# A change to a kernel

A Trainium2 kernel in raw Bass. Each change is traced through the code before it is run; then its result is given, and at the end why.

## The inputs

From the reference program:

~~~python
D_MODEL = 1024
BATCH = 1
SEQ = 256
DEPTH = 1
HEAD_DIM = 64
Q_BLOCK = 128
EPS = 1e-6
NEG = -1e30
FORCE_SCORE = 1e4
SB_HEADS = 8
SB_W = SB_HEADS * HEAD_DIM
NSA_HEADS = 8
NSA_GROUPS = 2
NSA_HPG = NSA_HEADS // NSA_GROUPS
NSA_W = NSA_HEADS * HEAD_DIM
NSA_KV_W = NSA_GROUPS * HEAD_DIM
CMP_LEN = 32
CMP_STRIDE = 16
SEL_BLOCK = 64
SEL_TOPN = 4
WINDOW = 256
HGRN_HEADS = 4
HGRN_DK = 128
HGRN_DV = 128
HGRN_K_W = HGRN_HEADS * HGRN_DK
HGRN_V_W = HGRN_HEADS * HGRN_DV
HGRN_CHUNK = 64
N_BRANCH = 3
IN_SPLITS = (SB_W, SB_W, SB_W, NSA_W, 6 * NSA_KV_W, 3 * NSA_HEADS, HGRN_K_W, HGRN_K_W, HGRN_V_W, HGRN_V_W, N_BRANCH * D_MODEL)
IN_WIDTH = sum(IN_SPLITS)
PEER_HEADS = 8
PEER_NKEYS = 128
PEER_EXPERTS = PEER_NKEYS * PEER_NKEYS
PEER_TOPK = 16
PEER_QDIM = 128
PEER_TOK_CHUNK = 128
DEPTH_2 = 2
N_A_LAYERS = DEPTH_2 // 2
N_B_LAYERS = DEPTH_2 - N_A_LAYERS
D_FF = 256 * ((8 * D_MODEL // 3 + 255) // 256)
CONV_WIDTH = 3
N_HEADS = D_MODEL // (2 * HEAD_DIM)
def setup_inputs(seed=0):
    out = dict(first_inputs(seed))
    for name, value in second_inputs(seed + 1).items():
        if name != "x":
            out[name + "_2"] = value
    return out
def setup_inputs(seed=0):
    import zlib
    import numpy as np
    out = dict(_drawn_inputs(seed))
    spreads = {}
    factors = {'norm_mix': 3.025,
     'norm_ffn': 15.169,
     'hgrn_norm': 6.316,
     'g_kv_2': 3.285,
     'g_subln_2': 50.901,
     'nsa_cmp_pe': 5.588}
    for name, (base, spread) in spreads.items():
        noise = np.random.default_rng([zlib.crc32(name.encode()), seed]).standard_normal(out[name].shape)
        drawn = base * np.exp(spread * noise) if base else spread * noise
        out[name] = jnp.asarray(drawn.astype(out[name].dtype))
    for name, factor in factors.items():
        out[name] = (out[name] * factor).astype(out[name].dtype)
    return out
~~~

## The kernel

This version passes the check below. Parts that the changes do not touch are left out, as marked.

~~~python
from contextlib import ExitStack
import concourse.bass as bass
import concourse.mybir as mybir
import numpy as np
F32, F32R = mybir.dt.float32, mybir.dt.float32r
U32 = mybir.dt.uint32
ALU = mybir.AluOpType
ACT = mybir.ActivationFunctionType
AX = mybir.AxisListType
P = 128
T, D = 256, 1024
TT = T // P
KD = D // P
# ... lines 14 to 21 left out
KEYS = (slice(0, P), slice(P, BW))
# ... lines 23 to 27 left out
F_FF = 2816
FF_STEPS = F_FF // 256
# ... lines 30 to 36 left out
ROW = 2 * D
# ... lines 38 to 43 left out
def plan_panels():
    plan = []
    def add(name, count, pieces=1, words=PANEL, banks=(0, 1), spare=0):
        for j in range(count):
            b = banks[j % len(banks)] if banks else None
            plan.append((name, pieces, words, b, (b is not None) + spare))
    add("sb", 6)
    add("nsa_q", 2, pieces=4)
    add("nsa_kv", 3)
    add("nsa_gate", 1, words=KD * N_GATES, banks=(1,))
    add("hg", 8, banks=(1,))
    for _ in range(3):
        add("merge", 4, banks=(1, 0))
        add("branch", 2, pieces=2, banks=())
    add("w_out", 4, banks=())
# ... lines 59 to 65 stand in the diff
        add(name, 1, banks=())
    ffn("ffn0")
    add("conv_in", 1, spare=1)
    add("conv_in", 1, banks=(2,))
    add("conv_in", 9, banks=(0, 1, 2))
    add("conv_out", 4, banks=())
    ffn("ffn1")
    add("kv", 1, spare=1)
    add("kv", 4)
    ffn("ffn2")
    add("q", 1, spare=1)
# ... lines 77 to 80 left out
PLAN = plan_panels()
NP = len(PLAN)
# ... lines 83 to 85 left out
BANK = [e[3] for e in PLAN]
WORDS = [e[2] for e in PLAN]
LANDED = [16 * sum(PLAN[q][1] for q in range(p % SLOTS, p + 1, SLOTS)) for p in range(NP)]
EVAC = [sum(e[4] for e in PLAN[:p]) for p in range(NP + 1)]
SPARE = {n: k for k, n in enumerate(["ffn0", "conv_in", "ffn1", "kv", "ffn2", "q", "ffn3"])}
XPOSE = [("mix", 4), ("hg", 2), ("diff", 4)]
XBASE = {n: sum(b for _, b in XPOSE[:k]) for k, (n, _) in enumerate(XPOSE)}
# ... lines 93 to 98 left out
TILE_AT = {n: KD * k for k, n in enumerate(["f0", "conv", "f1", "kv", "f2", "attn", "f3"])}
GAIN = {n: KD * j for n, j in (("f0", 0), ("conv", 2), ("f1", 4), ("f2", 6), ("attn", 8), ("f3", 10))}
CMP_AT = KD * 12
GAIN.update(mix=P, peer=P + KD, kv=P + 2 * KD)
TAPS = P + 3 * KD
GAIN["diff"] = TAPS + CONV_W * KD
KEYS_AT = GAIN["diff"] + 1
assert CMP_AT + CMP_LEN == P
NORMS = [("mix", 2, 1 / D, 1.0), ("hg", 8, 1 / 128, 1.0), ("peer", 2, 1 / D, 1.0), ("final", 2, 1 / D, 1.0),
# ... lines 108 to 111 left out
NIDX = {n: k for k, (n, *_) in enumerate(NORMS)}
HEAD_NORMS = ("hg", "diff")
POSTS = [("p0", "conv"), ("pc", "f1"), ("p1", "kv"), ("p2", "attn"), ("pa", "f3"), ("p3", None)]
POST_AT = {n: k for k, (n, _) in enumerate(POSTS)}
HALF_AT = {after: k for k, (_, after) in enumerate(POSTS) if after}
HALVES = 2
HALVED = ["peer"] + [n for pair in POSTS for n in pair if n]
SUMS = {n: sum(0 if m in HEAD_NORMS else HALVES if m in HALVED else 1 for m, *_ in NORMS[:k + 1]) for k, (n, *_) in enumerate(NORMS)}
SCALE = {n: scale / factor ** 2 for n, _, scale, factor in NORMS}
BIAS = {n: EPS / factor ** 2 for n, _, _, factor in NORMS}
# ... lines 122 to 124 left out
SUM_STEPS = [1 if n in ("pc", "pa") else 3 for n, _ in POSTS]
# ... lines 126 to 131 left out
def build(nc, io):
    ctx = ExitStack()
    with ctx:
        place = {}
        def sb(name, shape, dt=F32):
            place[name] = -(-nc.sbuf_base // 32) * 32
            return ctx.enter_context(nc.sbuf_tensor(name, shape, dt))
        def over(name, shape, at, skip=0, dt=F32):
            return nc.alloc_sbuf_tensor_at(name, shape, dt, offset=place[at] + skip)
        def sem(name):
            return ctx.enter_context(nc.semaphore(name))
        raw = [sb(f"raw{s}", [P, PANEL]) for s in range(SLOTS)]
        hi = [sb(f"hi{s}", [P, PANEL], F32R) for s in range(SLOTS)]
# ... lines 145 to 152 stand in the diff
        al = sb("al", [P, 2, T], F32R)
        ident = sb("ident", [P, P])
        cols = sb("cols", [P, KEYS_AT + PE_KEYS])
        rowbuf = sb("rowbuf", [P, 3, P])
        gb = sb("gb", [P, D])
        minus_half = sb("minus_half", [P, 16])
        slopes = sb("slopes", [P, 8])
        ss = sb("ss", [P, len(NORMS), 16])
        rstd = sb("rstd", [P, len(NORMS), 16])
        iota16 = sb("iota16", [P, PE_K])
        ARENA = 16968
        arena = sb("arena", [P, ARENA])
        top = [0]
        def carve(*shape, at=None, dt=None):
            n = int(np.prod(shape))
            a = top[0] if at is None else at
            top[0] = a + n
            assert top[0] <= ARENA, (top[0], ARENA)
            v = arena[:, a:a + n]
            if dt is not None:
                v = v.bitcast(dt)
            if len(shape) == 2:
                v = v.rearrange("p (a b) -> p a b", a=shape[0])
            if len(shape) == 3:
                v = v.rearrange("p (a b c) -> p a b c", a=shape[0], b=shape[1])
            return v
# ... lines 179 to 187 left out
        sb_u = [carve(BW) for _ in range(2)]
        sb_p = [carve(BW) for _ in range(2)]
        sb_e = [[carve(P + 1), carve(T + 1)] for _ in range(2)]
        sb_a = [carve(BW) for _ in range(2)]
        sb_pt = [carve(3, P) for _ in range(2)]
# ... lines 193 to 196 left out
        cmp_blk = [carve(2, CMP_LEN // 2, N_CMP) for _ in range(2)]
# ... lines 198 to 207 left out
        n_sc = [carve(BW) for _ in range(4)]
        n_pt = [carve(3, P) for _ in range(4)]
# ... lines 210 to 220 left out
        m_t = carve(KD, T, at=mixer_base - CMP_LEN * HD)
        m_tmp = [carve(4, T, at=nsa_base + 4 * T * half) for half in range(2)]
        top[0] = 0
        late = [(FIRST["ffn0"] + j) % SLOTS for j in (1, 2)]
        home = [carve(ROW) for _ in range(6)]
# ... lines 226 to 232 stand in the diff
        q_last = home[4]
        xt = home[5].rearrange("p (k t) -> p k t", k=KD)
        assert len(rows) == PE_K and place["ol"] == place["oh"] + 4 * 3 * PAIRS * T and place["al"] == place["ah"] + 4 * 2 * T
        diag = over("diag", [P, DIAGS, P], "ah")[:, :, :]
        pe_sc = carve(2, PE_HEADS, PE_KEYS)
# ... lines 238 to 250 left out
        idx_now = sb("idx_now", [P, PE_K], U32)
        top[0] = 0
        spare_raw = carve(PANEL)
        spare_hi, spare_lo = (over(f"spare_{w}", [P, PANEL], "arena", 4 * top[0] + 4 * PANEL * j, F32R)[:, :] for j, w in enumerate(("hi", "lo")))
# ... lines 255 to 260 stand in the diff
        lam_in, lam_dot, lam_exp, lam = carve(4, HD), carve(2), carve(2), carve(1)
        stage_base = top[0] = -(-top[0] // 8) * 8
        cv_b, cv_c, cv_z = carve(2, T), carve(2, T), carve(2, T)
        cv_u = carve(2, T + CONV_W - 1)
        cv_tok = [carve(TT, PC) for _ in range(2)]
        top[0] = stage_base
        kvh, kvl = (over(f"kv{w}", [P, KD, T], "arena", 4 * top[0] + 4 * KD * T * j, F32R)[:, :, :] for j, w in enumerate("hl"))
# ... lines 268 to 270 left out
        df_sc = [carve(BW) for _ in range(4)]
        df_pt = [carve(3, P) for _ in range(2)]
        df_k = over("df_k", [P, DIFF_HEADS, T], "oh", 4 * D)[:, :, :]
        df_v = over("df_v", [P, TT, D], "ol", 4 * D)[:, :, :]
        df_o = xn[:, :, :]
        fh, fl = oh[:, 0, 0:2, :], ol[:, 0, 0:2, :]
        yh = oh[:, :, :, :].rearrange("p b k t -> p (b k) t")[:, 0:KD, :]
        yl = ol[:, :, :, :].rearrange("p b k t -> p (b k) t")[:, 0:KD, :]
        PS = ctx.enter_context(nc.psum_tensor("ps", [P, 4, 512], F32))
        ACC = ctx.enter_context(nc.psum_tensor("acc", [P, 4, 512], F32))
        def bank(b):
            return PS[:, b, :] if b < 4 else ACC[:, b - 4, :]
# ... lines 283 to 294 left out
        panel_used = sem("panel_used")
        evacuated = sem("evacuated")
# ... lines 297 to 331 left out
        out_summed, x_added = sem("out_summed"), sem("x_added")
        q_rows, q_turned, xt_ready = sem("q_rows"), sem("q_turned"), sem("xt_ready")
        q_last_ready, q_done, q_copied = sem("q_last_ready"), sem("q_done"), sem("q_copied")
        pe_chain, idx_ready, idx_copied = sem("pe_chain"), sem("idx_ready"), sem("idx_copied")
        row_landed = [sem(f"row_landed{k}") for k in range(PE_K)]
# ... lines 337 to 342 stand in the diff
        df_exp, df_mixed, df_turned, df_pt_ready = sem("df_exp"), sem("df_mixed"), sem("df_turned"), sem("df_pt_ready")
        df_out, df_o_ready = sem("df_out"), sem("df_o_ready")
        def wait(eng, s, value):
            if not isinstance(value, int) or value > 0:
                eng.wait_ge(s, value)
        def along(table, p, m=0, i=0):
            return table[p] + i * (table[p + m] - table[p]) if m else table[p]
# ... lines 350 to 364 left out
        def _(sp):
# ... lines 366 to 376 left out
            for j in range(2):
                wait(sp, lo_done, p - (SLOTS - 1))
                dst = raw[p % SLOTS][:, :].rearrange("p (k q d) -> p k q d", k=KD, q=4)
# ... lines 380 to 412 left out
            sp.dma_start(q_last.rearrange("p (k n) -> p k n", k=KD), rows_1024(io["peer_w_q"][0], 3 * PC)).then_inc(q_last_ready, 16)
            def load_spare(s, src):
# ... lines 415 to 418 left out
                sp.dma_start(spare_raw.rearrange("p (k n) -> p k n", k=KD), src).then_inc(spare_ready, 16)
            def load_ffn(f, s, following):
                l, k = f // 2, f % 2
                gate, up, down = (io[f"w_ffn_{n}_2"][l, k] for n in ("gate", "up", "down"))
# ... lines 423 to 427 left out
                if f == 0:
                    sp.wait_ge(panel_used, p0 - (SLOTS - 1))
                load(p0, column(gate, 0))
                if f == 0:
                    load_spare(s, column(up, 0))
                with sp.Fori(1, FF_STEPS) as i:
                    load(p0 + 1, column(gate, i), 3, i - 1)
                    load(p0 + 2, column(up, i), 3, i - 1)
# ... lines 436 to 438 left out
                load(p0 + 3 * FF_STEPS - 2, down_rows(FF_STEPS - 1))
# ... lines 440 to 472 left out
        def _(pool):
# ... lines 474 to 486 left out
            def norm_tile(name, t):
                k = NIDX[name]
                _, w, scale, factor = NORMS[k]
                c = slice(t * w // TT, (t + 1) * w // TT)
# ... lines 491 to 554 left out
            def gather(n):
                pool.wait_ge(idx_ready, n + 1)
                for r in range(GROUPS):
                    if isinstance(n, int) and r == 0:
                        pool.wait_ge(panel_used, FIRST["peer_q"])
                    if isinstance(n, int) and r == 1:
                        norm_tile("peer", 1)
                    if isinstance(n, int) and r == EARLY:
                        pool.wait_ge(panel_used, FIRST["ffn0"])
# ... lines 564 to 595 left out
            pool.wait_ge(evacuated, EVAC[FIRST["o"]])
# ... lines 597 to 609 left out
        def _(act):
            def split(p, m=0, i=0):
                s = p % SLOTS
                act.wait_ge(raw_ready[s], along(LANDED, p, m, i))
                wait(act, panel_used, p + m * i - (SLOTS - 1))
                nc.scalar.activation(hi[s][:, 0:WORDS[p]], raw[s][:, 0:WORDS[p]], ACT.Copy).then_inc(hi_done, 1)
            def evac(p, out, func=ACT.Copy, scale=1.0, in_=None, m=0, i=0):
                act.wait_ge(panel_used, p + m * i + 1)
                nc.scalar.activation(out, bank(BANK[p]) if in_ is None else in_, func, scale=scale).then_inc(evacuated, 1)
# ... lines 619 to 670 left out
            def step_nsa(p):
# ... lines 672 to 676 left out
                else:
                    k_, v_ = ((n_ksel, n_vsel), (n_kwin, n_vwin))[p - c0 - 1]
                    act.wait_ge(panel_used, p + 1)
                    b = bank(BANK[p])
                    nc.scalar.activation(k_, b[:, 0:T], ACT.Copy)
                    nc.scalar.activation(v_, b[:, T:2 * T].rearrange("p (t n) -> p t n", t=TT), ACT.Copy).then_inc(evacuated, 1)
# ... lines 683 to 704 left out
            evac(g0, gate_rows[0:N_GATES], func=ACT.Sigmoid, in_=bank(BANK[g0])[0:N_GATES, 0:T])
            act.wait_ge(gate_turned, 1)
            nc.scalar.activation(n_gate, bank(BANK[g0])[:, T:T + TT * N_GATES].rearrange("p (t n) -> p t n", t=TT), ACT.Copy).then_inc(gate_ready, 1)
# ... lines 708 to 800 left out
            for p in range(m0 + 4, FIRST["w_out"]):
                split(p + 2)
                if BANK[p] is not None:
# ... lines 804 to 806 left out
            for n, f in enumerate((slice(0, 4), slice(4, 6), slice(6, 8))):
                act.wait_ge(m_added, 3 + n)
                nc.scalar.activation(xh[:, f, :], m_t[:, f, :], ACT.Copy).then_inc(m_hi, 1)
# ... lines 810 to 812 left out
            act.wait_ge(panel_used, FIRST["w_out"])
            nc.scalar.activation(wo_hi, raw[p % SLOTS][:, :], ACT.Copy).then_inc(hi_done, 1 + 4)
            def square_rows(t):
                k = NIDX["peer"]
                for b in range(HALVES):
                    act.wait_ge(x_added, HALVES * t + b + 1)
                    half = slice(b * 512, (b + 1) * 512)
# ... lines 820 to 855 left out
            def weights(n):
                for r in range(GROUPS):
                    own = slice(r * GROUP, (r + 1) * GROUP)
# ... lines 859 to 871 left out
            def turn_tile(name, t, out=xh):
                for g, ks in enumerate(TILE_KS):
                    if name in TURN_AT:
                        act.wait_ge(tile_turned[t], TURN_AT[name] + g + 1)
                    else:
                        act.wait_ge(tile_lo[t], TILE_AT[name] - KD + ks[-1] + 1)
                    for k in ks:
                        c = GAIN[name] + k
                        nc.scalar.activation(out[:, k, t * P:(t + 1) * P], turned_tile(t, k), ACT.Copy, scale=cols[:, c:c + 1]).then_inc(tile_hi[t], 1)
            def split_spare(s):
                act.wait_ge(spare_ready, 16 * (s + 1))
                wait(act, spare_used, s)
                nc.scalar.activation(spare_hi, spare_raw, ACT.Copy).then_inc(spare_hi_done, 1)
# ... lines 885 to 916 stand in the diff
                k, after = NIDX[name], dict(POSTS)[name]
                n = X_AT[name]
                half = [slice(b * 512, (b + 1) * 512) for b in range(HALVES)]
                def square(t, b):
                    act.wait_ge(*sums[t][b])
# ... lines 922 to 952 left out
            def down_sums(name, f):
                return [[(sum_ready, SUM_AT[name] + 1), (sum_ready, SUM_AT[name] + 2)],
                        [(sum_ready, SUM_AT[name] + 3), (panel_used, FIRST[f"ffn{f}"] + 3 * FF_STEPS - 1)]]
            def project_sums(name, stage):
                p = FIRST[stage]
                return [[(panel_used, p + 2), (sum_ready, SUM_AT[name] + 1)], [(panel_used, p + 2), (panel_used, p + 4)]]
# ... lines 959 to 966 left out
            act.wait_ge(panel_used, p0 + 1)
# ... lines 968 to 972 left out
            for w, out in enumerate((cv_b, cv_c)):
                act.wait_ge(tok_turned, w + 1)
                nc.scalar.activation(out.rearrange("p f t -> p (f t)"), bank(w), ACT.Copy).then_inc(evacuated, 1)
# ... lines 976 to 995 left out
            def evac_v(j, b):
                nc.scalar.activation(df_v[:, :, j * PC:(j + 1) * PC], bank(b).rearrange("p (t n) -> p t n", t=TT), ACT.Copy).then_inc(evacuated, 1)
# ... lines 998 to 1000 left out
            act.wait_ge(panel_used, p0 + 1)
# ... lines 1002 to 1007 left out
            act.wait_ge(panel_used, p0 + 2)
# ... lines 1009 to 1011 left out
            act.wait_ge(panel_used, p0 + 3)
# ... lines 1013 to 1023 left out
            nc.scalar.activation(flat_k(1), bank(1), ACT.Copy).then_inc(evacuated, 1)
# ... lines 1025 to 1062 left out
            turn("diff", xh, "diff")
# ... lines 1064 to 1070 left out
        def _(dve):
# ... lines 1072 to 1081 left out
            def square(rows, dump, out):
                return v.scalar_tensor_tensor(out=dump, in0=rows, scalar=1.0, in1=rows, op0=ALU.mult, op1=ALU.mult, accum_out=out)
# ... lines 1084 to 1089 left out
            def turn(name, out_hi, out_lo, gain):
                for b in range((SEND[name] - SBASE[name]) // 2):
                    dve.wait_ge(turned_hi, SBASE[name] + 2 * b + 2)
                    src = (PS if name == "diff" else ACC)[:, b, :].rearrange("p (k t) -> p k t", k=2)
# ... lines 1094 to 1106 left out
            turn("mix", xh, xl, "mix")
# ... lines 1108 to 1110 left out
            def compressed():
                dve.wait_ge(evacuated, EVAC[FIRST["nsa_kv"] + 1])
                half = CMP_STRIDE // 2
                for g in range(2):
                    own = slice(g * HD, (g + 1) * HD)
# ... lines 1116 to 1286 left out
            def merged_low(f, n):
                dve.wait_ge(m_hi, n)
                v.tensor_tensor(xl[:, f, :], m_t[:, f, :], xh[:, f, :].bitcast(F32), ALU.subtract).then_inc(m_lo, 1)
            def merged(u):
                b, half = divmod(u, 2)
                dve.wait_ge(panel_used, m0 + MERGE_STEP * b + 4 + half + 1)
# ... lines 1293 to 1314 left out
            for p in range(m0 + 4, FIRST["w_out"]):
# ... lines 1316 to 1320 left out
                if p == m0 + 2 * MERGE_STEP + 4:
                    merged_low(slice(0, 4), 1)
# ... lines 1323 to 1328 left out
            def add_output(t):
                for b in range(HALVES):
                    if t:
                        dve.wait_ge(panel_used, FIRST["w_out"] + 2 * (b + 1))
# ... lines 1333 to 1336 left out
            def scale_rows(t):
                dve.wait_ge(x_added, HALVES * (t + 1))
                dve.wait_ge(rstd_ready[t], NIDX["peer"] + 1)
                for b in range(HALVES):
                    half = slice(b * 512, (b + 1) * 512)
# ... lines 1342 to 1373 left out
            def best_keys(n, t, h):
                then, sync, done = best_links(n, 0)
                scores = PS[:, :, :].rearrange("p (a g) (h k) -> p a (g h) k", a=2, h=PE_HEADS // 2) if t else pe_sc
                own = scores[:, :, bass.ds(h, 1), :].rearrange("p a h k -> p a (h k)")
                if isinstance(n, int) and n == 0:
                    own = PS[:, 0:2, 0:PE_KEYS]
# ... lines 1380 to 1422 left out
            def dots(n, t, r):
                for k in range(r * GROUP, (r + 1) * GROUP):
                    dve.wait_ge(row_landed[k], 16 * (n + 1))
                    v.scalar_tensor_tensor(out=rows[k][:, 0:D], in0=rows[k][:, 0:D], scalar=1.0, in1=xn[:, t, :], op0=ALU.mult, op1=ALU.mult,
                                           accum_out=pe_h[:, k:k + 1]).then_inc(u_used, 1)
            def weigh(n, r):
                own = slice(r * GROUP, (r + 1) * GROUP)
# ... lines 1430 to 1465 left out
            dve.wait_ge(panel_used, FIRST["ffn0"])
# ... lines 1467 to 1472 left out
            def turn_tile(name, t, out_hi=xh, out_lo=xl, groups=range(len(TILE_KS))):
                own = slice(t * P, (t + 1) * P)
# ... lines 1475 to 1501 left out
                dve.wait_ge(rstd_ready[t], k + 1)
                v.tensor_scalar(xn[:, t, :], x[:, t, :], rstd[:, k, t:t + 1], None, ALU.mult).then_inc(rows_ready[t], 1)
            turn_tile("f0", 0, groups=(2,))
            turn_tile("f0", 1)
            split_spare(SPARE["ffn0"])
# ... lines 1507 to 1536 stand in the diff
                product(p0 + 2, i, 3, i - 1)
                rest(i, fh, fl)
                if last + 1 < NP:
                    split(last + 1)
            def post(name, between=None, out_hi=xh, out_lo=xl):
                k, after = NIDX[name], dict(POSTS)[name]
                u, n = GAINS_AT[name], X_AT[name]
                half = [slice(b * 512, (b + 1) * 512) for b in range(HALVES)]
# ... lines 1545 to 1586 left out
            def conv(j):
# ... lines 1588 to 1595 left out
                dve.wait_ge(evacuated, along(EVAC, p0 + 1, 3, j))
                dve.wait_ge(panel_used, p0 + 3 * j + 2)
                v.tensor_tensor(cv_u[:, :, CONV_W - 1:], cv_c, bank(2).rearrange("p (f t) -> p f t", f=2), ALU.mult).then_inc(evacuated, 1)
                dve.wait_ge(evacuated, along(EVAC, p0 + 2, 3, j))
                wait(dve, cv_lo, j)
                tap = lambda w, f: cols[:, bass.ds(2 * j + (TAPS + w * KD + f), 1)]
# ... lines 1602 to 1686 left out
            for t in range(TT):
                own = slice(t * DIFF_HEADS, (t + 1) * DIFF_HEADS)
# ... lines 1689 to 1691 left out
            turn("diff", xh, xl, "diff")
# ... lines 1693 to 1698 left out
        def _(pe):
            def mm(out, l, r, first, last):
                return nc.tensor.matmul(out, l, r, start=first, stop=last)
            def begin(p, m=0, i=0):
                pe.wait_ge(lo_done, p + m * i + 1)
                if BANK[p] is not None:
                    wait(pe, evacuated, along(EVAC, p, m, i) - 1)
            def exact3(out, lh, ll, rh, rl, first, last):
                mm(out, lh, rh, first, False)
                mm(out, lh, rl, False, False)
                return mm(out, ll, rh, False, last)
            def views(p, kt):
                if p is None:
                    return [w.rearrange("p (k n) -> p k n", k=kt) for w in (spare_hi, spare_lo)]
                if p == FIRST["w_out"] + 3:
                    return [w.rearrange("p (k n) -> p k n", k=kt) for w in (wo_hi, wo_lo)]
                s = p % SLOTS
                return [w[s][:, :WORDS[p]].rearrange("p (k n) -> p k n", k=kt) for w in (hi, lo)]
            def feature_tile(p, f, out, kt=KD, rh=xh, rl=xl, stream=None):
                wh, wl = views(p, kt)
                c = slice(f * P, (f + 1) * P)
                for k in range(kt):
# ... lines 1721 to 1725 left out
                    last = exact3(out, wh[:, k, c], wl[:, k, c], rh[:, k, :], rl[:, k, :], k == 0, k == kt - 1)
                return last
            def token_tile(p, t, out, c=slice(0, PC), lh=xh, ll=xl, ks=range(KD), stream=None):
                wh, wl = views(p, KD)
                r = slice(t * P, (t + 1) * P)
# ... lines 1731 to 1737 left out
            def panel_a(p, m=0, i=0, stream=None, rh=xh, rl=xl):
                begin(p, m, i)
                for f in range(2):
                    last = feature_tile(p, f, bank(BANK[p])[:, f * T:(f + 1) * T], rh=rh, rl=rl, stream=None if f else stream)
                last.then_inc(panel_used, 1)
            def panel_b(p, m=0, i=0, n=PC, lh=xh, ll=xl):
# ... lines 1744 to 1746 left out
                last.then_inc(panel_used, 1)
# ... lines 1748 to 1767 left out
            def fill(p, parts=(0, 1)):
                if 0 in parts:
                    pe.wait_ge(lo_done, p + 1)
                    wait(pe, evacuated, EVAC[p] - (0 if h0 <= p <= m0 else 1))
# ... lines 1772 to 1781 left out
                if 1 in parts:
                    last.then_inc(panel_used, 1)
# ... lines 1784 to 1787 left out
            def sb_pair(i):
                j = 3 * (i // 2)
                pe.wait_ge(evacuated, EVAC[j + 1] + 1)
# ... lines 1791 to 1807 left out
                pe.wait_ge(evacuated, EVAC[j + 2] + 1)
                wait(pe, o_lo, i)
                for a in range(2):
# ... lines 1811 to 1815 left out
                    mm(bank(3)[r, P:T], sb_v[:, 1, val], sb_pt[a][:, 2, :], False, True).then_inc(sb_out, 1)
# ... lines 1817 to 1820 left out
            wh, wl = views(g0, KD)
            for k in range(KD):
                last = exact3(bank(BANK[g0])[0:N_GATES, 0:T], wh[:, k, :], wl[:, k, :], xh[:, k, :], xl[:, k, :], k == 0, k == KD - 1)
            last.then_inc(panel_used, 1)
# ... lines 1825 to 1838 left out
            pe.wait_ge(evacuated, EVAC[g0])
# ... lines 1840 to 1844 left out
            for g in range(2):
                if g:
                    pe.wait_ge(evacuated, EVAC[h0])
# ... lines 1848 to 1875 left out
            def nsa_sum(h, i, a):
                pe.wait_ge(n_pt_ready, 8 * i + 8)
                r = slice(a * HD, (a + 1) * HD)
                for t in range(TT):
                    out = bank(2)[r, t * P:(t + 1) * P]
                    mm(out, vc[0:CPAD, a, :], n_ptc[0:CPAD, a, t, :], True, False)
                    for br, val in enumerate((n_vsel, n_vwin)):
                        pt = n_pt[2 * br + a]
                        for s in range(t + 1):
                            last = mm(out, val[:, s, r], pt[:, t + s, :], False, br == 1 and s == t)
# ... lines 1886 to 1900 left out
            def hg_head(i):
                if i == 0:
                    pe.wait_ge(o_lo, 2 * PAIRS)
                for l in range(LEVELS):
                    pe.wait_ge(h_lev, 18 * i + 2 * l + 2)
                    for t in range(TT):
                        c = slice(t * P, (t + 1) * P)
                        mm(ACC[:, 2 * t + l // 4, (l % 4) * P:(l % 4 + 1) * P], k_lev[:, l, c], q_lev[:, l, c], True, True)
                pe.wait_ge(h_lev, 18 * i + 18)
                wait(pe, h_cross, i)
                mm(bank(3)[:, 0:P], k_x, q_x, True, True).then_inc(h_scored, 1)
                fill(m0 + 2 + i // 2, (i % 2,))
                wait(pe, h_o_ready, i)
                for t in range(TT):
                    pe.wait_ge(h_masked, 2 * i + t + 1)
                    out = bank(2)[:, t * P:(t + 1) * P]
                    for l in range(LEVELS):
                        last = mm(out, a_m[t][:, l, :], hg_i[:, t, i * P:(i + 1) * P], l == 0, l == LEVELS - 1 and t == 0)
                pe.wait_ge(h_cross, i + 1)
                mm(out, a_x, hg_i[:, 0, i * P:(i + 1) * P], False, True).then_inc(h_out, 1)
            for i in range(HG_HEADS):
                hg_head(i)
            def branch(p):
                b, half = (p - m0) // MERGE_STEP, (p - m0) % MERGE_STEP - 4
                begin(p)
# ... lines 1926 to 1928 left out
                last.then_inc(panel_used, 1)
            for p in range(m0 + 4, FIRST["w_out"]):
                if BANK[p] is not None:
# ... lines 1932 to 1940 left out
            def out_tile(j, t, ks=range(KD)):
                return token_tile(w0 + j, t, bank(2 * t + j // 2)[:, j % 2 * PC:(j % 2 + 1) * PC], ks=ks)
            def turn_rows(t, g):
# ... lines 1944 to 1947 left out
                for k in range(4):
                    c = slice((4 * g + k) * P, (4 * g + k + 1) * P)
                    last = nc.tensor.transpose(bank((0 if t else 4) + g)[:, k * P:(k + 1) * P], xn[:, t, c], ident[:, :])
                last.then_inc(q_turned, 1)
            def query(t, h):
# ... lines 1953 to 1958 left out
                w = (raw[(q0 + j) % SLOTS][:, :] if j < 3 else q_last).rearrange("p (k n) -> p k n", k=KD)
                wait(pe, q_copied, n - 1)
                for k in range(KD):
                    if k % 4 == 0:
                        pe.wait_ge(xt_ready, 2 * t + k // 4 + 1)
                    last = mm(bank(6 + n % 2)[:, 0:P], w[:, k, f * P:(f + 1) * P], xt[:, k, t * P:(t + 1) * P], k == 0, k == KD - 1)
                last.then_inc(q_done, 1)
            def scores(t, h, out):
                pe.wait_ge(q_copied, PE_HEADS * t + h + 1)
                for a in range(2):
                    r = slice(a * HD, (a + 1) * HD)
                    last = mm(out[a], pe_q[r, h, t * P:(t + 1) * P], cols[r, KEYS_AT:KEYS_AT + PE_KEYS], True, True)
# ... lines 1971 to 1974 left out
            def later_scores(h):
                last = scores(1, h, [PS[:, 2 * a + h // 4, h % 4 * P:(h % 4 + 1) * P] for a in range(2)])
                if h % 2:
                    last.then_inc(panel_used, 1)
            pe.wait_ge(evacuated, EVAC[w0])
            for j in range(4):
                begin(w0 + j)
# ... lines 1982 to 1989 left out
            out_tile(0, 1).then_inc(panel_used, 1)
# ... lines 1991 to 1998 left out
            out_tile(1, 1, range(6, 8)).then_inc(panel_used, 1)
            out_tile(2, 1).then_inc(panel_used, 1)
            out_tile(3, 1).then_inc(panel_used, 1)
# ... lines 2002 to 2015 left out
            for t in range(TT):
                def expert_sums(n, first=False, final=False):
                    for k in range(PE_K):
                        pe.wait_ge(diag_ready, PE_K * n + k + 1)
                        pe.wait_ge(row_landed[k], 16 * (n + 1))
                        for half in range(2):
                            last = mm(ACC[:, 2 * t + half, :], diag[:, k % DIAGS, :], rows[k][:, D + half * 512:D + (half + 1) * 512],
# ... lines 2023 to 2029 left out
            def turn_tile(name, t):
# ... lines 2031 to 2033 left out
                for ks in TILE_KS:
                    for k in ks:
                        if k == KD // 2 and name in HALF_AT:
# ... lines 2037 to 2039 left out
            def begin_spare(p, s):
                pe.wait_ge(spare_lo_done, s + 1)
                wait(pe, evacuated, EVAC[p])
            def first_pair(stage, stream, lh=xh, ll=xl):
# ... lines 2044 to 2046 left out
                for t in range(TT):
                    if stream in TURN_AT:
                        turn_tile(stream, t)
                    if not t:
                        begin(p)
                    last = tile(0, t)
                    if t:
                        last.then_inc(panel_used, 1)
# ... lines 2055 to 2063 left out
            def ffn(f, stream):
                p0 = FIRST[f"ffn{f}"]
                def down_part(p, t, half, u=(ah, al), first=False, final=False):
                    wh, wl = views(p, 2)
                    for k in range(2):
                        c, w = slice(t * P, (t + 1) * P), slice(half * 512, (half + 1) * 512)
                        last = exact3(ACC[:, 2 * t + half, :], u[0][:, k, c], u[1][:, k, c], wh[:, k, w], wl[:, k, w],
                                      first and k == 0, final and k == 1)
                    return last
                def down(p, i, m=0, r=0, first=False):
                    begin(p, m, r)
                    pe.wait_ge(ff_lo, FF_STEPS * f + i + 1)
                    for t in range(TT):
# ... lines 2077 to 2100 stand in the diff
                    down_part(p + 2, 0, half)
                begin(p + 3)
                pe.wait_ge(ff_lo, FF_STEPS * (f + 1))
                for half in range(2):
                    down_part(p + 3, 0, half, u=(fh, fl), final=True).then_inc(sum_ready, 1)
                for half in range(2):
                    last = down_part(p + 2, 1, half)
                last.then_inc(panel_used, 1)
                down_part(p + 3, 1, 0, u=(fh, fl), final=True).then_inc(sum_ready, 1)
                down_part(p + 3, 1, 1, u=(fh, fl), final=True).then_inc(panel_used, 1)
            def project(name, lh, ll, late=None, stream=None):
                p = FIRST[name]
                def tile(j, t, ks=range(KD), stream=None):
                    return token_tile(p + j, t, ACC[:, 2 * t + j // 2, j % 2 * PC:(j % 2 + 1) * PC], lh=lh, ll=ll, ks=ks, stream=stream)
                begin(p)
                early = 0
                if late is not None:
                    early = KD - 2
# ... lines 2119 to 2121 left out
                for t in range(TT):
                    last = tile(0, t, range(early, KD), stream)
                last.then_inc(panel_used, 1)
                begin(p + 1)
                for t in range(TT):
                    last = tile(1, t)
                last.then_inc(panel_used, 1)
                begin(p + 2)
                tile(2, 0)
                begin(p + 3)
                tile(3, 0).then_inc(sum_ready, 1)
                tile(2, 1).then_inc(panel_used, 1)
                tile(3, 1).then_inc(panel_used, 1)
# ... lines 2135 to 2138 left out
            for f in range(2):
                last = feature_tile(p0 + 1, f, bank(2)[:, f * T:(f + 1) * T])
                if f:
                    last.then_inc(panel_used, 1)
# ... lines 2143 to 2149 left out
            with pe.Fori(1, 4) as j:
                for w in range(3):
                    panel_a(p0 + 2 + w, 3, j - 1)
# ... lines 2153 to 2159 left out
            for j in (3, 4):
                panel_a(p0 + j, rh=kvh, rl=kvl)
            ffn(2, "f2")
            p0 = FIRST["q"]
            panel_a(p0, rh=kvh, rl=kvl)
# ... lines 2165 to 2170 left out
            for j in range(4):
                panel_a(p0 + 1 + j, stream=None if j else "attn")
            def diff_scores(h, b):
                pe.wait_ge(df_staged, 2 * h + 2)
                for c in range(2):
                    u, r = 2 * b + c, slice(c * HD, (c + 1) * HD)
                    wait(pe, df_max, 2 * h - 3 + c)
                    for t in range(TT):
                        last = mm(bank(4 + u)[:, KEYS[t]], df_qs[r, b, t * P:(t + 1) * P], df_ks[r, b, 0:(t + 1) * P], True, True)
# ... lines 2180 to 2186 left out
            def diff_values(h, b):
# ... lines 2188 to 2191 left out
                mm(out[:, 0:P], df_pt[b][:, 0, :], val(0), True, True)
                mm(out[:, P:2 * P], df_pt[b][:, 1, :], val(0), True, False)
                mm(out[:, P:2 * P], df_pt[b][:, 2, :], val(1), False, True).then_inc(df_out, 1)
# ... lines 2195 to 2206 left out
            project("o", xh, xl, stream="diff")
            ffn(3, "f3")
def kernel(**inputs):
# ... lines 2210 to 2214 left out
    for name, a in inputs.items():
        a = np.ascontiguousarray(a)
        arrays[f"in_{name}"] = a
        io[name] = nc.dram_tensor(f"in_{name}", a.shape, mybir.dt.from_np(a.dtype), kind="ExternalInput").ap()
    io["out"] = nc.dram_tensor("out_0", (1, T, D), F32, kind="ExternalOutput").ap()
# ... lines 2220 to 2222 left out
~~~

## The check

Each version is built for the chip and then run in the instruction-level simulator with its race detector on. The run must end, and the outputs must be finite and agree with the reference within bounds. A version can fail by a data race, a semaphore race, a deadlock, NaN or inf, wrong values, a read of memory that it has not written, or a refusal by the build. The simulator fills memory that was never written with NaN and refuses most reads of bytes that still belong to an earlier tile. The race detector takes semaphore waits and drains, with what follows from them, as order. Queue order serves between TensorE's matmuls and transposes, except in the row-tile case below; on another engine it does not order a compute instruction's write after an earlier compute instruction's read, whatever the distance. It also counts as data races, when nothing orders them, two engines on one PSUM bank and 32-partition quadrant, reads included; two matmuls from different row tiles of one tiling mode into one bank and quadrant; and two Pool instructions in which different Q7 cores both read or both write the same 16 partitions, the cores being counted from each operand's start partition. A wait on an engine's compute instruction covers its earlier compute instructions. Most reads of SBUF or PSUM bytes last written under another tensor's name are refused, padding included.

## Change 1, to the kernel above

~~~diff
--- before.py
+++ after.py
@@ -59,7 +59,7 @@
     add("peer_q", 3, banks=())
     add("peer_q", 1, pieces=0, banks=())
     def ffn(name):
-        add(name, 1, spare=1)
+        add(name, 1)
         for _ in range(1, FF_STEPS):
             add(name, 2)
             add(name, 1, banks=())
@@ -145,8 +145,8 @@
         lo = [sb(f"lo{s}", [P, PANEL], F32R) for s in range(SLOTS)]
         x = sb("x", [P, TT, D])
         xn = sb("xn", [P, TT, D])
-        xh = sb("xh", [P, KD, T], F32R)
-        xl = sb("xl", [P, KD, T], F32R)
+        xboth = sb("xboth", [P, KD, 2, T], F32R)
+        xh, xl = xboth[:, :, 0, :], xboth[:, :, 1, :]
         oh = sb("oh", [P, 3, PAIRS, T], F32R)
         ol = sb("ol", [P, 3, PAIRS, T], F32R)
         ah = sb("ah", [P, 2, T], F32R)
@@ -226,7 +226,7 @@
         rows = [over(f"rows{j}", [P, ROW], "oh", 4 * ROW * j)[:, :] for j in range(3)]
         rows += home[1:4]
         rows += [over(f"rows_{w}{s}", [P, ROW], f"{w}{s}")[:, :] for w in ("hi", "lo") for s in late]
-        rows += [over(f"rows_{w}", [P, ROW], w)[:, :] for w in ("xh", "xl")]
+        rows += [over(f"rows_x{j}", [P, ROW], "xboth", 4 * ROW * j)[:, :] for j in range(2)]
         rows += [home[4], home[5], raw[late[0]][:, :], home[0]]
         EARLY = 3
         wo_hi, wo_lo = (over(f"wo_{w}", [P, PANEL], o, 0, F32R)[:, :] for w, o in (("hi", "oh"), ("lo", "ol")))
@@ -255,6 +255,7 @@
         carve(2 * PANEL)
         ff_at = top[0]
         ff_s, ff_a = carve(2, T), carve(2, T)
+        ff_x = [carve(2, T) for _ in range(2)]
         sq_dump = carve(4, 512, at=ff_at)
         causal = carve(len(BLOCKS), P)
         df_mx, df_sum, df_r = carve(4, TT), carve(4, TT), carve(4, TT)
@@ -337,6 +338,7 @@
         u_used, v_used, diag_ready = sem("u_used"), sem("v_used"), sem("diag_ready")
         best_ready, exp_done, gelu_done, act_ready = sem("best_ready"), sem("exp_done"), sem("gelu_done"), sem("act_ready")
         ff_hi, ff_lo = sem("ff_hi"), sem("ff_lo")
+        ff_cross, ff_silu, ff_done = sem("ff_cross"), sem("ff_silu"), sem("ff_done")
         cv_pad, cv_chain, cv_y, cv_hi, cv_lo = sem("cv_pad"), sem("cv_chain"), sem("cv_y"), sem("cv_hi"), sem("cv_lo")
         lam_loaded, lam_dots, lam_exped = sem("lam_loaded"), sem("lam_dots"), sem("lam_exped")
         df_staged, df_scored, df_chain, df_max = sem("df_staged"), sem("df_scored"), sem("df_chain"), sem("df_max")
@@ -885,32 +887,42 @@
             def ffn(f, following=None):
                 p0 = FIRST[f"ffn{f}"]
                 last = p0 + 3 * FF_STEPS - 2
-                def silu(p, m=0, r=0):
+                def cross(p, up, m=0, r=0):
                     act.wait_ge(panel_used, p + m * r + 1)
-                    act.wait_ge(evacuated, along(EVAC, p, m, r))
-                    nc.scalar.activation(ff_s.rearrange("p f t -> p (f t)"), bank(BANK[p]), ACT.Silu).then_inc(evacuated, 1)
-                def upper(p, down_done, m=0, r=0, out=ah[:, :, :]):
-                    act.wait_ge(evacuated, along(EVAC, p, m, r) + 2)
+                    act.wait_ge(evacuated, along(EVAC, p, m, r) - 1)
+                    nc.scalar.activation(ff_x[up], PS[:, 2 * up:2 * up + 2, T:2 * T], ACT.Copy).then_inc(ff_cross, 1)
+                def silu(p, i, m=0, r=0):
+                    act.wait_ge(evacuated, along(EVAC, p, m, r) + 1)
+                    act.wait_ge(ff_done, FF_STEPS * f + i)
+                    nc.scalar.activation(ff_s, ff_s, ACT.Silu).then_inc(ff_silu, 1)
+                def upper(i, down_done, out=ah[:, :, :]):
+                    act.wait_ge(ff_done, FF_STEPS * f + i + 1)
                     act.wait_ge(panel_used, down_done)
                     nc.scalar.activation(out, ff_a, ACT.Copy).then_inc(ff_hi, 1)
                 split(p0 + 1)
-                silu(p0)
+                act.wait_ge(panel_used, p0 + 1)
+                act.wait_ge(evacuated, EVAC[p0])
+                nc.scalar.activation(ff_s.rearrange("p f t -> p (f t)"), bank(0), ACT.Silu).then_inc(evacuated, 1)
                 split(p0 + 2)
                 act.wait_ge(ff_turned, f + 1)
                 nc.scalar.activation(ah.rearrange("p f t -> p (f t)"), bank(3), ACT.Copy).then_inc(ff_hi, 1)
                 with act.Fori(1, FF_STEPS - 1) as i:
                     split(p0 + 3, 3, i - 1)
+                    cross(p0 + 1, 0, 3, i - 1)
                     split(p0 + 4, 3, i - 1)
-                    silu(p0 + 1, 3, i - 1)
+                    silu(p0 + 1, i, 3, i - 1)
+                    cross(p0 + 2, 1, 3, i - 1)
                     split(p0 + 5, 3, i - 1)
-                    upper(p0 + 1, p0 + 4 + 3 * (i - 1), 3, i - 1)
+                    upper(i, p0 + 4 + 3 * (i - 1))
                 i = FF_STEPS - 1
                 split(p0 + 3, 3, i - 1)
+                cross(p0 + 1, 0, 3, i - 1)
                 split(p0 + 4, 3, i - 1)
+                silu(p0 + 1, i, 3, i - 1)
                 if following is not None:
                     split_spare(following)
-                silu(p0 + 1, 3, i - 1)
-                upper(p0 + 1, p0, 3, i - 1, fh)
+                cross(p0 + 2, 1, 3, i - 1)
+                upper(i, p0, fh)
                 if last + 1 < NP:
                     split(last + 1)
             def post(name, sums, between=None, out=xh):
@@ -1507,30 +1519,36 @@
             def ffn(f, following=None):
                 p0 = FIRST[f"ffn{f}"]
                 last = p0 + 3 * FF_STEPS - 2
+                def gate_sum(i):
+                    dve.wait_ge(ff_cross, 2 * ((FF_STEPS - 1) * f + i) - 1)
+                    v.tensor_tensor(ff_s, PS[:, 0:2, 0:T], ff_x[0], ALU.add).then_inc(evacuated, 1)
                 def product(p, i, m=0, r=0):
-                    dve.wait_ge(evacuated, along(EVAC, p, m, r))
-                    dve.wait_ge(panel_used, p + m * r + 1)
-                    wait(dve, ff_lo, FF_STEPS * f + i)
-                    v.tensor_tensor(ff_a.rearrange("p f t -> p (f t)"), ff_s.rearrange("p f t -> p (f t)"), bank(BANK[p]), ALU.mult)\
-                        .then_inc(evacuated, 1)
+                    dve.wait_ge(ff_cross, 2 * ((FF_STEPS - 1) * f + i))
+                    v.tensor_tensor(ff_x[1], PS[:, 2:4, 0:T], ff_x[1], ALU.add).then_inc(evacuated, 1)
+                    dve.wait_ge(evacuated, along(EVAC, p, m, r) + 1)
+                    dve.wait_ge(ff_silu, (FF_STEPS - 1) * f + i)
+                    dve.wait_ge(ff_lo, FF_STEPS * f + i)
+                    v.tensor_tensor(ff_a, ff_s, ff_x[1], ALU.mult).then_inc(ff_done, 1)
                 def rest(i, up=ah[:, :, :], out=al[:, :, :]):
                     dve.wait_ge(ff_hi, FF_STEPS * f + i + 1)
                     v.tensor_tensor(out, ff_a, up.bitcast(F32), ALU.subtract).then_inc(ff_lo, 1)
                 split(p0 + 1)
                 dve.wait_ge(evacuated, EVAC[p0] + 1)
                 dve.wait_ge(spare_used, SPARE[f"ffn{f}"] + 1)
-                v.tensor_tensor(ff_a.rearrange("p f t -> p (f t)"), ff_s.rearrange("p f t -> p (f t)"), bank(1), ALU.mult).then_inc(evacuated, 1)
+                v.tensor_tensor(ff_a.rearrange("p f t -> p (f t)"), ff_s.rearrange("p f t -> p (f t)"), bank(1), ALU.mult).then_inc(ff_done, 1)
                 split(p0 + 2)
                 dve.wait_ge(ff_hi, FF_STEPS * f + 1)
                 v.tensor_tensor(al.rearrange("p f t -> p (f t)"), bank(3), ah.bitcast(F32).rearrange("p f t -> p (f t)"), ALU.subtract).then_inc(ff_lo, 1)
                 with dve.Fori(1, FF_STEPS - 1) as i:
                     split(p0 + 3, 3, i - 1)
+                    gate_sum(i)
                     split(p0 + 4, 3, i - 1)
                     product(p0 + 2, i, 3, i - 1)
                     split(p0 + 5, 3, i - 1)
                     rest(i)
                 i = FF_STEPS - 1
                 split(p0 + 3, 3, i - 1)
+                gate_sum(i)
                 split(p0 + 4, 3, i - 1)
                 if following is not None:
                     split_spare(following)
@@ -2077,24 +2095,41 @@
                         for half in range(2):
                             last = down_part(p, t, half, first=first)
                     last.then_inc(panel_used, 1)
+                def wide(p, up, m=0, r=0, second=None):
+                    begin(p, m, r)
+                    wh, wl = views(p, KD)
+                    for h in range(2):
+                        if h and second:
+                            pe.wait_ge(*second)
+                        out, c = bank(2 * up + h), slice(h * P, (h + 1) * P)
+                        for k in range(KD):
+                            both = xboth[:, k, :, :].rearrange("p a t -> p (a t)")
+                            if k < KD - 1:
+                                mm(out, wh[:, k, c], both, k == 0, False)
+                                mm(out[:, 0:T], wl[:, k, c], xh[:, k, :], False, False)
+                            else:
+                                mm(out[:, 0:T], wl[:, k, c], xh[:, k, :], False, False)
+                                last = mm(out, wh[:, k, c], both, False, True)
+                    last.then_inc(panel_used, 1)
                 first_pair(f"ffn{f}", stream)
-                panel_a(p0 + 1)
-                pe.wait_ge(evacuated, EVAC[p0] + 2)
+                pe.wait_ge(evacuated, EVAC[p0 + 1])
+                wide(p0 + 1, 0, second=(ff_done, FF_STEPS * f + 1))
+                pe.wait_ge(ff_done, FF_STEPS * f + 1)
                 rows = ff_a.rearrange("p f t -> p (f t)")
                 for j in range(2):
                     for t in range(TT):
                         last = nc.tensor.transpose(bank(3)[:, j * T + t * P:j * T + (t + 1) * P],
                                                    rows[:, t * PC + j * P:t * PC + (j + 1) * P], ident[:, :])
                 last.then_inc(ff_turned, 1)
-                panel_a(p0 + 2)
+                wide(p0 + 2, 1, second=(ff_lo, FF_STEPS * f + 1))
                 down(p0 + 3, 0, first=True)
                 with pe.Fori(2, FF_STEPS - 1) as i:
-                    panel_a(p0 + 1, 3, i - 1)
-                    panel_a(p0 + 2, 3, i - 1)
+                    wide(p0 + 1, 0, 3, i - 1)
+                    wide(p0 + 2, 1, 3, i - 1)
                     down(p0 + 3, i - 1, 3, i - 1)
                 p = p0 + 3 * FF_STEPS - 5
-                panel_a(p)
-                panel_a(p + 1)
+                wide(p, 0)
+                wide(p + 1, 1)
                 begin(p + 2)
                 pe.wait_ge(ff_lo, FF_STEPS * (f + 1) - 1)
                 for half in range(2):
~~~

### Trace

1. Hunks, in order.
 - Plan: the first ffn panel counts one evacuation instead of two.
 - `xboth` [P, 8, 2, 256] F32R replaces `xh` and `xl`, which become views of it.
 - Rows 10 and 11 become `rows_x0` and `rows_x1` over `xboth`.
 - `ff_x`: two [2, T] buffers carved before `sq_dump`.
 - New semaphores `ff_cross`, `ff_silu`, `ff_done`.
 - ACT ffn: `cross` copies the second halves of banks 0,1 or 2,3; Silu runs in place on `ff_s`.
 - DVE ffn: `gate_sum`, and `product` split into a sum and a multiply.
 - PE ffn: `wide` writes banks 0,1 (gate) or 2,3 (up) with 512-column matmuls.

2. Counts. With E = EVAC[p0], EVAC[p0+1] = E+1, EVAC[p0+2] = E+2 and EVAC[p0+4] = E+3, a stride of 2 per step. Increments are the first Silu (E+1), `gate_sum(1)` (E+2), the up sum (E+3), and on to E+21 at i = 10, which equals 1 + 2*10 planned. The first product now goes to `ff_done`, so the plan and the increments agree.

3. Space and layout. `xboth` is 8*2*256*4 = 16384 bytes, the sum of the old pair, and two rows of 8192 bytes fill it. `ff_s`, `ff_a` and two `ff_x` take 4*512 = 2048 words, exactly what `sq_dump` takes from `ff_at`. `causal` therefore stays where it was.

4. Does another name own bytes that `wide` reads? It reads `xboth[:, k, :, :]`; `xh` and `xl` are views of that same tensor and both halves are rewritten by the f0 turn before `first_pair` consumes them. Row 10 now covers k 0..3 of both halves. The gather's first group waits `panel_used >= FIRST["peer_q"]`, so w_out has finished with both halves. Whether the f0 turn follows the last expert sums lies in lines left out; any xh write depends on a PE transpose, and the printed lines show nothing that makes the new split worse.

5. Arithmetic of `wide`. For k = 0, `mm(out, wh, both, True, False)` starts all 512 columns: wh·xh in 0:256 and wh·xl in 256:512. Then wl·xh adds to 0:256, whose bits are set. At k = 7 the wl product comes first and the wide one closes. Adding the two halves gives the same three products as `exact3`. The output is 512 fp32, one bank, which the Trainium skill's PSUM page gives as the limit.

6. Are banks 0,1 free at i = 1? PE waits `EVAC[p0 + 1]` = E+1, the Silu that read bank 0, and before h = 1 waits `ff_done` 11f+1, the product that read bank 1. For bank 3 at up 1, `second=(ff_lo, FF_STEPS * f + 1)` covers the DVE read, which itself follows ACT's `ff_hi`. Bank 2 holds no ffn data then; earlier stage users precede the xh/xl that `first_pair` has already consumed.

7. Later trips. At i = 2 gate `begin` waits E+3-1 = E+2: `gate_sum(1)`, which waited for the cross. Up 2 waits E+4-1 = E+3: up sum 1, after its cross. At i = 10 gate waits E+18+2 = E+20-1+1 by a slip; recomputed, E+1+18-1 = E+18, and `gate_sum(9)` reaches E+2+16 = E+18. ACT and DVE never meet on one bank: each sum waits the cross through `ff_cross`, 2(10f+i)-1 and 2(10f+i), 20 increments per ffn, all by ACT.

8. Can `cross` overwrite `ff_x` early? Gate cross i waits E+2(i-1), `gate_sum(i-1)`. Up cross i waits E+1+2(i-1), only up sum i-1, while the multiply still reads `ff_x[1]`. ACT's preceding `silu(i)` waits `ff_done` 11f+i, which is product i-1. That read has ended.

9. `ff_s` on DVE: `gate_sum(i)` writes what the multiply i-1 read on the same queue, which queue order does not cover. It waits `ff_cross`, whose cross i follows on ACT the wait of `upper(i-1)` on `ff_done` 11f+i. For i = 1, ACT earlier waited `ff_turned`, and PE waited `ff_done` 11f+1 before the transposes. Silu i waits E+2+2(i-1), exactly `gate_sum(i)`; the multiply waits `ff_silu` 10f+i.

10. Same-engine read after write: the DVE page warns that the DRAIN after every DVE op does not make it safe. The up sum writes `ff_x[1]` and the multiply reads it, with `along(EVAC, p0+2) + 1` = E+3+2(i-1) between, its own increment. `rest` reads `ff_a` after `ff_hi`, which follows `ff_done`. The multiply's rewrite of `ff_a` waits `ff_lo` 11f+i, so `rest(i-1)` and ACT's copy are over; at i = 1 that also covers PE's transposes.

11. Deadlock at i = 1. ACT: split p0+3, cross gate, split p0+4, silu, cross up, split p0+5, upper. DVE: split p0+3, gate_sum, split p0+4, product, split p0+5, rest. PE: gate 1, up 1, down 0, gate 2. Silu needs gate_sum, which needs only the gate cross. DVE's split p0+4 needs an ACT split issued before silu. Product needs the up cross, which needs up 1 with panel p0+2 already split. Upper waits p0+4, down 0, which needs `ff_lo` 11f+1 and panel p0+3. No wait points back. The tail puts `split_spare` ahead of the up cross on ACT and ahead of product on DVE, consistently.

12. `sq_dump` now covers `ff_x`. The squares run on ACT after `upper(10)`, which waited for product 10, and after sums that need `rest(10)`. In ffn0 these bytes were `home[3]`; PE's expert sums precede `panel_used` p0+2, on which the first cross waits. The next ffn's cross depends on the norm that consumed the squares.

13. Legality. Both DVE sums have one PSUM input and one SBUF input, with shapes [128, 2, 256] on all three operands. ACT reads two banks and writes SBUF. Successor stages take EVAC totals from the plan: the first waits E+20, gate sum 10.

14. Weighing. No fault follows from the printed lines. The riskiest access is the up cross overwriting `ff_x[1]`, closed by `act.wait_ge(ff_done, FF_STEPS * f + i)` in `silu`. Left-out uses of `xh` as a flat tensor, or of its place, remain a residual risk. The forecast is a pass.

Verdict before the run: it passes the check (chance of passing: 83 in 100).

### Result

The version passed the check. It also gave the right result on a Trainium2 chip.

## Why change 1 passed

A near version failed with a data race:

~~~text
PsumBankConflict: PSUM bank conflict (core 0): PE WRITE(ps) and the earlier Activation READ(ps) both use PSUM bank 0, partitions 0-31, and nothing orders them: the earlier instruction is Activation instruction #631 and engine PE is only synchronized with Activation instructions through #630.
Prior Instruction I-1771 : ACT Activation wait:S[evacuated]>=32 out=[dt.float32@arena_set+6144:[[16968, 128], [1, 512]]] in=[dt.float32@ps_set:[[2048, 128], [1, 512]], 0, 1, 0] func=ActivationFunctionType.Silu  update:S[evacuated]++1
[cut]
~~~

From that version to this one:

~~~diff
--- before.py
+++ after.py
@@ -2113,4 +2113,5 @@
                     last.then_inc(panel_used, 1)
                 first_pair(f"ffn{f}", stream)
+                pe.wait_ge(evacuated, EVAC[p0 + 1])
                 wide(p0 + 1, 0, second=(ff_done, FF_STEPS * f + 1))
                 pe.wait_ge(ff_done, FF_STEPS * f + 1)
~~~

The easiest break was the first `wide` in `ffn`, which without its added wait can write bank 0 while the first Silu may still be reading it.

For ffn0 the plan gives EVAC[p0] = 32: 6 sb, 2 nsa_q, 3 nsa_kv, 1 gate, 8 hg and 12 merge. The Silu on `bank(0)` waits 32 and raises `evacuated` to 33.

Before the change, `add(name, 1, spare=1)` made EVAC[p0 + 1] = 34, so `begin(p0 + 1)` waited 33 and covered that Silu. With `add(name, 1)` EVAC[p0 + 1] is 33, and `begin` waits one less, 32, a value that `evacuated` has before that Silu runs.

The added `pe.wait_ge(evacuated, EVAC[p0 + 1])` restores 33. Without it the near version's message shows exactly this: a PE write and the Silu waiting `S[evacuated]>=32`, both on bank 0, with PE ordered only through Activation #630 and the Silu being #631. The message does not print the PE instruction; it is likely the first matmul of `wide`.

The deciding rule, two engines on one bank and quadrant, comes from the message and the stated check; the Trainium skill's PSUM page states it for the chip too. Bank 1 has its own guard, `second=(ff_done, FF_STEPS * f + 1)`, before the second half of `wide`.

The trace in hindsight. The forecast was right. Step 6 decided it: it names `EVAC[p0 + 1]` = E+1 as the Silu that read bank 0, the order whose absence made the near version fail. It did not show that `begin` alone gives only E, the consequence of the plan edit in step 2. Step 14 ranks the `ff_x[1]` overwrite as riskiest; that order holds, but the near run points to bank 0.

Step 7 corrects its own slip to E+18, which recounts correctly.

Step 4 (the f0 turn after the expert sums), step 6 (earlier use of bank 2) and part of step 13 (later stages' waits) rested on left-out lines. The simulator pass settles them for the checker, and the separate chip run gave the right result.

To carry over. When a change lowers a panel's planned evacuation count, recompute each wait derived from that running total and check that it still covers the last reader of the PSUM bank the next matmul writes.
